# A change to a kernel

A Trainium2 kernel in raw Bass. Each change is traced through the code before it is run; then its result is given, and at the end why.

## The inputs

From the reference program:

~~~python
D_MODEL = 1024
BATCH = 1
SEQ = 256
DEPTH = 2
CHUNK = 64
D_A = D_MODEL // 2
S5_H = 16
S5_G = D_A // S5_H
S5_P = 64
DT_MIN = 1e-3
DT_MAX = 1e-1
D_B = D_MODEL - D_A
POOL_WINDOWS = (2, 4, 8, 16)
POOL_GROUPS = len(POOL_WINDOWS)
POOL_C = D_B // POOL_GROUPS
SB_HEADS = 16
SB_HEAD_DIM = D_MODEL // SB_HEADS
SB_BLOCK = 128
N_EXPERTS = 16
N_EXPERT_GROUPS = 4
EXPERTS_PER_GROUP = N_EXPERTS // N_EXPERT_GROUPS
TOP_K = 2
D_EXPERT = 512
PLE_DIM = 256
DEEPNORM_ALPHA = (2 * DEPTH) ** 0.25
DEEPNORM_BETA = (8 * DEPTH) ** -0.25
LN_EPS = 1e-5
N_EVEN = (DEPTH + 1) // 2
N_ODD = DEPTH // 2
F32 = jnp.float32
DEPTH_2 = 4
N_MIXERS = 3
N_CONV_LAYERS = (DEPTH_2 + 2) // 3
N_LRU_LAYERS = (DEPTH_2 + 1) // 3
N_MLA_LAYERS = DEPTH_2 // 3
CONV_WIDTH = 3
LRU_WIDTH = 1280
LRU_BLOCKS = 10
LRU_BLOCK_W = LRU_WIDTH // LRU_BLOCKS
LRU_CONV_WIDTH = 4
LRU_C = 8.0
MLA_HEADS = 8
Q_LORA_RANK = 384
KV_LORA_RANK = 256
QK_NOPE_DIM = 128
QK_ROPE_DIM = 64
V_HEAD_DIM = 128
Q_BLOCK = 128
def setup_inputs(seed=0):
    out = dict(first_inputs(seed))
    for name, value in second_inputs(seed + 1).items():
        if name != "x":
            out[name + "_2"] = value
    return out
def setup_inputs(seed=0):
    import zlib
    import numpy as np
    out = dict(_drawn_inputs(seed))
    spreads = {}
    factors = {'s5_lambda_re': 8.0,
     's5_c_im': 2.755,
     'lru_conv_b_2': 8.0,
     'lru_gate_a_b_2': 8.0,
     'lru_gate_x_b_2': 8.0,
     'mla_q_norm_2': 8.0,
     'mla_kv_norm_2': 8.0,
     'mla_qn_norm_2': 8.0,
     'mla_qr_norm_2': 8.0,
     'mla_kn_norm_2': 8.0,
     'mla_kr_norm_2': 8.0}
    for name, (base, spread) in spreads.items():
        noise = np.random.default_rng([zlib.crc32(name.encode()), seed]).standard_normal(out[name].shape)
        drawn = base * np.exp(spread * noise) if base else spread * noise
        out[name] = jnp.asarray(drawn.astype(out[name].dtype))
    for name, factor in factors.items():
        out[name] = (out[name] * factor).astype(out[name].dtype)
    return out
~~~

## The kernel

This version passes the check below. Parts that the changes do not touch are left out, as marked.

~~~python
import math
import concourse.bass as bass
import numpy as np
from concourse import mybir
from contextlib import ExitStack
from itertools import groupby
F32 = mybir.dt.float32
F32R = mybir.dt.float32r
BF16 = mybir.dt.bfloat16
I32 = mybir.dt.int32
ACT = mybir.ActivationFunctionType
ALU = mybir.AluOpType
AX = mybir.AxisListType
D = 1024
T = 256
P = 128
KC = D // P
TT = T // P
HALF = D // 2
BLOCKS_PER_TILE = 8
SLAB = 4
SLABS_PER_TILE = BLOCKS_PER_TILE // SLAB
TILE = BLOCKS_PER_TILE * P
RING = 6
LEAD = 4
N_EXPERTS = 16
GROUPS = 4
# ... lines 28 to 33 left out
D_FF = 2816
# ... lines 35 to 38 left out
LRU_CHUNKS = 10
SCRATCH = 13312
# ... lines 41 to 43 left out
STAGES = [("s5",), ("moe", 0), ("sb",), ("moe", 1), ("conv", 0), ("ffn", 0), ("lru",), ("ffn", 1),
# ... lines 45 to 62 left out
    starts, at = [], 0
# ... lines 64 to 69 left out
SIGNALS = {
# ... lines 71 to 82 left out
    "dve": ["step", "start lo", "x", "x_lo", "rms variance", "rstd", "rstd copy", "z", "variance", "c_lo",
            "h", "h_lo", "logits", "groups", "gates", "ple part", "order", "slots", "xg_lo", "y_lo",
            "log mag", "theta", "minus c_im", "rotated", "r", "scanned", "states", "pooled", "pooled lo", "pool out",
            "s5 y", "yg lo", "gated y",
            "k", "v copy", "softplus", "conv c", "conv h", "conv b", "conv out",
# ... lines 88 to 94 stand in the diff
        self.semaphores, self.known = semaphores, known
        self.new, self.count, self.last = {}, {}, None
    def __getitem__(self, name):
        return self.semaphores[name]
    def next(self, name, *index, tile=None):
        self.last = name
        self.count[name] = self.count.get(name, 0) + 1
        self.new[(name,) + index] = self.count[name]
        if tile is not None:
            self.new["tile", tile] = (name, self.count[name])
        return 1
    def at(self, name, *index):
        return self.known[(name,) + index] if self.known else 1
# ... lines 108 to 112 left out
def build(nc, dram, columns, stages, known):
    starts, n_tiles = stream_plan(stages)
    ctx = ExitStack()
    with ctx:
        def sb(name, shape, dtype=F32):
            return ctx.enter_context(nc.sbuf_tensor(name, shape, dtype))
        def sem(name):
            return ctx.enter_context(nc.semaphore(name))
        raw = sb("raw", [P, RING, TILE])
# ... lines 122 to 127 stand in the diff
        c_lo = sb("c_lo", [P, LRU_CHUNKS, T], F32R)
        p_hi = sb("p_hi", [P, 4, T], F32R)
        p_lo = sb("p_lo", [P, 4, T], F32R)
        rw = sb("rw", [P, KC, 2, N_EXPERTS], F32R)
        hidden_buf = sb("hidden_buf", [P, 8, T])
        h1n, silu_h, gated, h = (hidden_buf[:, 2 * i:2 * i + 2, :] for i in range(4))
# ... lines 134 to 137 left out
        var = sb("var", [P, T])
        tmp_r = sb("tmp_r", [P, T])
        tmp_n = sb("tmp_n", [P, T])
        ln_rows = sb("ln_rows", [P, 2, D])
# ... lines 142 to 145 left out
        ones = sb("ones", [P, P])
        order = sb("order", [P, GROUPS], I32)
        with nc.sbuf_tensor("scr", [P, SCRATCH], F32) as scr:
# ... lines 149 to 154 left out
        psum = [ctx.enter_context(nc.psum_tensor(f"bank{i}", [P, 2 * T], F32)) for i in range(8)]
        Q, Y = psum[:4], psum[4:]
        raw_in = [sem(f"raw_in{i}") for i in range(RING)]
        hi_done = sem("hi_done")
        lo_done = sem("lo_done")
        xt_in = sem("xt_in")
        x_in = sem("x_in")
        par_in = sem("par_in")
        p_in = sem("p_in")
        pos_in = sem("pos_in")
        s5_in = sem("s5_in")
# ... lines 166 to 168 left out
        did = {who: Did({name: sem(f"{who}_{name.replace(' ', '_')}") for name in names},
                        known and known[who]) for who, names in SIGNALS.items()}
        pe_did, act_did, dve_did, pool_did = did["pe"], did["act"], did["dve"], did["pool"]
        def region(at, *shape):
            size = math.prod(shape)
            ap = scr[:, at:at + size]
            if len(shape) == 2:
# ... lines 176 to 181 stand in the diff
            return par[:, at:at + n]
        def pair(ap, i):
            return ap[:, 2 * i:2 * i + 2, :]
        def bank(b):
            return b[:, :].rearrange("p (a t) -> p a t", t=T)
# ... lines 187 to 205 left out
        act_at, dve_at, pe_at = Stream(), Stream(), Stream()
        def split_hi(act, tiles=2):
            for n in range(act_at.tile, min(act_at.tile + tiles, n_tiles)):
                act.wait_ge(raw_in[n % RING], 16 * (n // RING + 1))
                if n >= RING:
                    used, count = pe_did.tile(n - RING)
                    act.wait_ge(used, count)
                nc.scalar.activation(w_hi[:, n % RING, :], raw[:, n % RING, :], ACT.Copy).then_inc(hi_done, 1)
                act_at.tile = n + 1
        def split_lo(dve, tiles=2):
            for n in range(dve_at.tile, min(dve_at.tile + tiles, n_tiles)):
                dve.wait_ge(hi_done, n + 1)
                nc.vector.tensor_tensor(w_lo[:, n % RING, :], raw[:, n % RING, :],
                                        w_hi[:, n % RING, :].bitcast(F32), ALU.subtract).then_inc(lo_done, 1)
                dve_at.tile = n + 1
        def lead_of(st):
            return (starts + [n_tiles])[st] + LEAD
        def block_of(t, b):
            s = slice(b * P, (b + 1) * P)
            return w_hi[:, t % RING, s], w_lo[:, t % RING, s]
# ... lines 226 to 228 left out
        def three(out, hi, lo, xh, xl, start, stop, shared=False):
            nc.tensor.matmul(out, hi, xh, start=start, stop=False, skip_group_check=shared)
            nc.tensor.matmul(out, hi, xl, start=False, stop=False, skip_group_check=shared)
            return nc.tensor.matmul(out, lo, xh, start=False, stop=stop, skip_group_check=shared)
# ... lines 233 to 237 left out
        def next_block(pe):
            t, b = divmod(pe_at.block, BLOCKS_PER_TILE)
            if b == 0:
                pe.wait_ge(lo_done, t + 1)
            pe_at.block += 1
            return t, b
        def signal_product(last, result, t, b):
            tile = t if b == BLOCKS_PER_TILE - 1 else None
            if result:
                last.then_inc(pe_did[result[0]], pe_did.next(*result, tile=tile))
            elif tile is not None:
                last.then_inc(pe_did["tile"], pe_did.next("tile", tile=tile))
        def product(pe, n_out, ks, xh, xl, out, fill, ready=None):
# ... lines 251 to 266 left out
        def before(pe, b):
            for who, label in drained.pop(number(b), []):
                pe.wait_ge(did[who][label[0]], did[who].at(*label))
        def after(b, *users):
            drained[number(b)] = list(users)
# ... lines 272 to 278 left out
        def link(engine, who, ins):
            ins.then_inc(did[who]["step"], did[who].next("step"))
            engine.wait_ge(did[who]["step"], did[who].count["step"])
# ... lines 282 to 359 left out
        def close_dve(dve, st):
            assert dve_at.tile == min(lead_of(st + 1), n_tiles), (st, dve_at.tile)
            if stages[st][0] in LN_STAGES:
                for tt in range(TT):
                    for half in range(2):
                        dve.wait_ge(pe_did["y"], pe_did.at("y", st, tt, half))
                        part = x[:, tt, half_of(half)]
                        if stages[st][0] == "moe":
                            ins = nc.vector.tensor_tensor(part, part, Y[2 * tt + half][:, :], ALU.add)
                        else:
                            if st == 0 and tt + half == 0:
                                dve.wait_ge(x_in, 16)
                            ins = nc.vector.scalar_tensor_tensor(part, part, ALPHA, Y[2 * tt + half][:, :], ALU.mult, ALU.add)
# ... lines 373 to 417 left out
        def first_x_act(act):
            for i in range(4):
                nc.scalar.activation(pair(x_hi, i), pair(x_first, i), ACT.Copy).then_inc(
                    act_did["x_hi"], act_did.next("x_hi", -1, i))
# ... lines 422 to 430 left out
        def input_ready(pe, st, tiles=range(TT)):
            def ready(k):
                if st and kind(st) == "raw":
                    if k % 4 == 0:
                        for tt in tiles:
                            pe.wait_ge(dve_did["x_lo"], dve_did.at("x_lo", st - 1, tt, k // 4))
                elif k % 2 == 0:
                    pe.wait_ge(dve_did["x_lo"], dve_did.at("x_lo", st - 1, k // 2))
            return ready
# ... lines 440 to 653 left out
                    mm.then_inc(pe_did["ple"], pe_did.next("ple", st, tt, half, tile=n if tt == TT - 1 else None))
# ... lines 655 to 767 left out
        def router_act(act):
            nc.scalar.activation(rw[:, :, 0, :], column("router_w", 0, KC * N_EXPERTS).rearrange("p (k e) -> p k e", e=N_EXPERTS), ACT.Copy).then_inc(
                act_did["start hi"], act_did.next("start hi", "router"))
        def router_dve(dve):
            dve.wait_ge(act_did["start hi"], act_did.at("start hi", "router"))
            nc.vector.tensor_tensor(rw[:, :, 1, :], column("router_w", 0, KC * N_EXPERTS).rearrange("p (k e) -> p k e", e=N_EXPERTS),
                                    rw[:, :, 0, :].bitcast(F32), ALU.subtract).then_inc(dve_did["start lo"], dve_did.next("start lo", "router"))
# ... lines 775 to 822 left out
            def v(ins):
                link(dve, "dve", ins)
# ... lines 825 to 1096 left out
            def tt(out, a_, b_, op):
                link(dve, "dve", nc.vector.tensor_tensor(out, a_, b_, op))
# ... lines 1099 to 1358 left out
            def fill(name, g, f, first=False):
                b = psum[f % 8]
                product(pe, 2, KC, x_hi, x_lo, lambda n: (b, bank(b)[:, n, :]), lambda n: (name, st, g) if n else None,
                        input_ready(pe, st) if first else None)
                after(b, ("dve", (name, st, g)))
# ... lines 1364 to 1431 left out
            def v(ins):
                link(dve, "dve", ins)
# ... lines 1434 to 1449 left out
            def v(ins):
                link(dve, "dve", ins)
# ... lines 1452 to 1554 left out
        GROUPS_OF_HEADS = {"k0": (3, 2), "k1": (3, 2), "r": (0, 3), "n0": (0, 3), "n1": (0, 3), "v0": (3, 2), "v1": (3, 2)}
# ... lines 1556 to 1778 left out
        def mla_dve(dve, st):
            def v(ins):
                link(dve, "dve", ins)
# ... lines 1782 to 1841 left out
            def normed(g, rows, cols):
                for tt in range(TT):
                    dst = rows[:, tt, cols].rearrange("p (h d) -> p h d", d=ROPE if g == "r" else P)
                    r = head_stat(head_r, g, tt)
                    nc.vector.tensor_tensor(dst, heads_of(head_bank(g, tt), g), r.unsqueeze(2).to_broadcast([P, r.shape[1], dst.shape[2]]), ALU.mult).then_inc(
# ... lines 1847 to 1884 left out
        TILES_S, SPANS, SPAN = 16, 8, 32
        s5_u = region(0, 4, T)
        s5_v = region(1024, 4, T)
        s5_e = [region(2048 + 512 * i, TILES_S, SPAN) for i in range(2)]
        s5_f = [region(3072 + 512 * i, TILES_S, SPAN) for i in range(2)]
        s5_mag = region(4096, 2, 512)
# ... lines 1891 to 1893 left out
        two_tiles = lambda at, step: scr[:, at:at + 2 * step].rearrange("p (n a) -> p n a", n=2)[:, :, 0:512]
        s5_turned = [[two_tiles(11264, 512), two_tiles(12288, 512)], [two_tiles(1024, 512), two_tiles(4096, 1024)]]
        s5_tanh = region(7168, 4, T)
# ... lines 1897 to 1903 stand in the diff
        s5_dt, s5_m, s5_ang, s5_turns, s5_size, s5_sin, s5_cos, s5_tmp = (cols16(small, i) for i in range(8))
# ... lines 1905 to 1915 stand in the diff
                    pe.wait_ge(act_did["uv"], act_did.at("uv", st, p // 4))
                if p == 0:
                    pe.wait_ge(s5_in, 16)
                for s in (2 * p, 2 * p + 1):
                    b = Q[s % 4]
                    before(pe, b)
                    rows = slice(32 * (s % 4), 32 * (s % 4) + 32)
                    for part in range(2):
                        last = nc.tensor.matmul(bank(b)[:, part, :], s5_b[rows, s // 4, part, :], s5_u[rows, s // 4, :],
                                                start=True, stop=True, skip_group_check=True,
                                                tile_position=(32 * (s % 4), 0))
# ... lines 1927 to 1989 stand in the diff
                    last = nc.scalar.activation(c_hi[:, 4 + 2 * i + n, :], sums[n][:, 2 * i + n, :], ACT.Copy)
                last.then_inc(act_did["pooled hi"], act_did.next("pooled hi", st, i))
            act.wait_ge(pe_did["pooled"], pe_did.at("pooled", st, 1))
            for i in range(2):
# ... lines 1994 to 2006 stand in the diff
                    act_did["glu"], act_did.next("glu", st, i))
            for i in range(2):
                act.wait_ge(dve_did["gated y"], dve_did.at("gated y", st, i))
                nc.scalar.activation(pair(c_hi, i), pair(s5_out, i), ACT.Copy, scale=0.5).then_inc(
                    act_did["c_hi"], act_did.next("c_hi", st, i))
            split_hi(act, lead_of(st + 1) - act_at.tile)
        def complex_times(v, out, a_, b_, t, conjugate=False):
            tt = nc.vector.tensor_tensor
            tt(t[0], a_[0], b_[0], ALU.mult)
            tt(t[1], a_[1], b_[1], ALU.mult)
            tt(t[2], a_[0], b_[1], ALU.mult)
            v(tt(t[3], a_[1], b_[0], ALU.mult))
            tt(out[0], t[0], t[1], ALU.add if conjugate else ALU.subtract)
            v(tt(out[1], t[3], t[2], ALU.subtract if conjugate else ALU.add))
        lam_re, lam_im = column("lam_re", 0, 16), column("lam_im", 0, 16)
        tt, stt, ts = nc.vector.tensor_tensor, nc.vector.scalar_tensor_tensor, nc.vector.tensor_scalar
        s5_k = carry.rearrange("p (a to fr s) -> p a to fr s", a=2, to=2, fr=2)
        def s5_angles_dve(dve, st):
            def v(ins):
                link(dve, "dve", ins)
            dve.wait_ge(s5_par_in, 16)
            dve.wait_ge(act_did["dt"], act_did.at("dt", st))
            tt(s5_m, lam_re, s5_dt, ALU.mult).then_inc(dve_did["log mag"], dve_did.next("log mag", st))
# ... lines 2030 to 2035 left out
        def s5_powers_dve(dve, st):
            def v(ins):
                link(dve, "dve", ins)
# ... lines 2039 to 2041 left out
            dve.wait_ge(act_did["mag"], act_did.at("mag", st))
# ... lines 2043 to 2045 left out
            v(ts(s5_num, lb_re, -1.0, None, ALU.add))
            complex_times(v, (f_re, f_im), (s5_num, lb_im), (lam_re, lam_im), (s5_dt, s5_turns, s5_size, s5_tmp), conjugate=True)
            v(tt(f_re, f_re, s5_den, ALU.mult))
# ... lines 2049 to 2055 stand in the diff
            at = [t[:, 0:16 * n].rearrange("p (s j) -> p s j", j=n) for t in s5_t]
            complex_times(v, [e[:, :, m + 1:m + 1 + n] for e in s5_e], [e[:, :, 1:1 + n] for e in s5_e],
                          [e[:, :, m:m + 1].to_broadcast([P, TILES_S, n]) for e in s5_e], at)
# ... lines 2059 to 2089 stand in the diff
                    s = 2 * p + n
                    dve.wait_ge(pe_did["drive"], pe_did.at("drive", st, s))
                    drive = bank(Q[s % 4]).rearrange("p q (c j) -> p q c j", j=SPAN)
                    for out, f, in ((by_f, s5_f[0]), (by_fi, s5_f[1])):
                        last = tt(out[:, n, :].rearrange("p (q c j) -> p q c j", q=2, j=SPAN), drive,
# ... lines 2095 to 2109 stand in the diff
                    if c == SPANS - 1:
                        ins.then_inc(dve_did["scanned"], dve_did.next("scanned", st, half))
# ... lines 2112 to 2173 stand in the diff
                    dve_did["gated y"], dve_did.next("gated y", st, i))
            for i in range(2):
# ... lines 2176 to 2185 stand in the diff
                w, dst, g = 2 ** level, sums[level % 2], slice(level, 4)
                nc.gpsimd.tensor_copy(dst[:, g, 0:w], src[:, g, 0:w])
                v(nc.gpsimd.tensor_tensor(dst[:, g, w:], src[:, g, w:], src[:, g, 0:T - w], ALU.add))
                src = dst
            count = column("pool_count", 0, 64).rearrange("p (g t) -> p g t", t=16)
# ... lines 2191 to 2209 stand in the diff
            expert_at = {}
            for st, s in enumerate(stages):
                if s[0] == "moe":
                    n = starts[st] + MOE_FIRST
                    for u in range(N_EXPERTS + 1):
                        parts = [(u, part) for part in range(8)] if u < N_EXPERTS else []
# ... lines 2216 to 2218 left out
            sp.dma_start(x_first, dram["xt"]).then_inc(xt_in, 16)
            for n in range(n_tiles):
                if n >= RING:
                    sp.wait_ge(lo_done, n - RING + 1)
# ... lines 2223 to 2225 left out
                else:
                    if at == (0, 0):
                        sp.wait_ge(dve_did["order"], dve_did.at("order", st))
                        first = [sp.value_load(order[0:1, pos:pos + 1]) for pos in range(GROUPS)]
                    u, part = at
                    source = dram["stream"][bass.DynSlice(first[u // 4] + (starts[st] + MOE_FIRST + EXPERT_TILES * (u % 4) + part), 1)].rearrange("a p n -> (a p) n")
                sp.dma_start(raw[:, n % RING, :], source).then_inc(raw_in[n % RING], 16)
            for tt in range(TT):
                for half in range(2):
                    sp.wait_ge(dve_did["x"], dve_did.at("x", len(stages) - 1, tt, half))
                    sp.dma_start(dram["out"][:, tt, half_of(half)], x[:, tt, half_of(half)]).then_inc(out_done, 16)
# ... lines 2237 to 2256 stand in the diff
            act.dma_start(par[:, 0:early], dram["par"][:, 0:early]).then_inc(s5_par_in, 16)
# ... lines 2258 to 2272 stand in the diff
                    s5_act(act, st)
                if s[0] == "moe":
# ... lines 2275 to 2289 left out
        def _(dve):
# ... lines 2291 to 2306 stand in the diff
                    s5_dve(dve, st)
# ... lines 2308 to 2323 left out
        def _(pe):
            pe.wait_ge(pool_did["ones"], pool_did.at("ones"))
# ... lines 2326 to 2344 left out
def blocks(w):
    k, n = w.shape
    return w.reshape(k // P, P, n // P, P).transpose(2, 0, 1, 3).reshape(-1, P, P)
def chunks(v):
    return np.ascontiguousarray(v.reshape(-1, P).T)
def slabs(w):
    k, n = w.shape
    return w.reshape(k // P, P, n // P, P).transpose(0, 2, 1, 3).reshape(-1, P, P)
def ffn_slabs(w1, w3, w2, widths):
    out, at = [], 0
# ... lines 2355 to 2372 left out
    columns, at = {}, 0
# ... lines 2374 to 2378 left out
def kernel(**inputs):
# ... lines 2380 to 2437 left out
    for stage in STAGES:
        kind = stage[0]
        if kind == "ffn":
            w = a["ffn_w_gu_2"][stage[1]]
            parts = ffn_slabs(w[:, :D_FF], w[:, D_FF:], a["ffn_w_down_2"][stage[1]], unit_widths())
        elif kind == "moe":
            proj, gate = a["ple_w_proj"][stage[1]], a["ple_w_gate"][stage[1]]
            parts = [slabs(proj[:, :HALF]), slabs(proj[:, HALF:]), slabs(gate[:, :HALF]), slabs(gate[:, HALF:])]
            for e in range(N_EXPERTS):
                w1, w3, w2 = (a[n][stage[1]][e] for n in ("moe_w1", "moe_w3", "moe_w2"))
# ... lines 2448 to 2455 stand in the diff
            parts = [blocks(w[:, :2 * D]), v, slabs(a["sb_w_out"][0])]
        elif kind == "conv":
            w = a["conv_w_in_2"][stage[1]].reshape(D, 3, 4, 2 * P)
            parts = [blocks(w[:, j, i]) for i in range(4) for j in (1, 2, 0)] + [slabs(a["conv_w_out_2"][stage[1]])]
        elif kind == "lru":
            w = blocks(a["lru_w_in_2"][0])
            inner = np.stack([a["lru_gate_a_w_2"][0].reshape(5, 2, P, P), a["lru_gate_x_w_2"][0].reshape(5, 2, P, P)], 1)
            parts = [w[80:], w[:16], inner.reshape(-1, P, P), w[16:80], slabs(a["lru_w_out_2"][0])]
        elif kind == "mla":
            w = a["mla_w_down_2"][0]
            q_rope, kv_ = np.concatenate([w[:, :384], w[:, 640:], w[:, 640:]], 1), w[:, 384:640]
            parts = []
# ... lines 2468 to 2477 left out
    _, n_tiles = stream_plan(STAGES)
# ... lines 2479 to 2493 left out
        dram = {name: nc.dram_tensor(f"in_{name}", v.shape, mybir.dt.from_np(v.dtype), kind="ExternalInput").ap()
                for name, v in arrays.items()}
        dram["out"] = nc.dram_tensor("out_x", (P, TT, D), F32, kind="ExternalOutput").ap()
        return nc, build(nc, dram, columns, STAGES, known)
    _, known = program(None)
# ... lines 2499 to 2502 left out
~~~

## The check

Each version is built for the chip and then run in the instruction-level simulator with its race detector on. The run must end, and the outputs must be finite and agree with the reference within bounds. A version can fail by a data race, a semaphore race, a deadlock, NaN or inf, wrong values, a read of memory that it has not written, or a refusal by the build. The simulator fills memory that was never written with NaN and refuses most reads of bytes that still belong to an earlier tile. The race detector takes semaphore waits and drains, with what follows from them, as order. Queue order serves between TensorE's matmuls and transposes, except in the row-tile case below; on another engine it does not order a compute instruction's write after an earlier compute instruction's read, whatever the distance. It also counts as data races, when nothing orders them, two engines on one PSUM bank and 32-partition quadrant, reads included; two matmuls from different row tiles of one tiling mode into one bank and quadrant; and two Pool instructions in which different Q7 cores both read or both write the same 16 partitions, the cores being counted from each operand's start partition. A wait on an engine's compute instruction covers its earlier compute instructions. Most reads of SBUF or PSUM bytes last written under another tensor's name are refused, padding included.

## Change 1, to the kernel above

~~~diff
--- before.py
+++ after.py
@@ -88,7 +88,7 @@
             "rec", "convolved", "gated", "inner lo", "gate", "half bias", "log a", "minus b2",
             "latent", "latent variance", "latent lo", "angle", "head variance", "normed", "rope",
             "turned copy", "minus max", "probabilities"],
-    "pool": ["step", "ones", "window sums", "states"],
+    "pool": ["step", "ones", "window sums"],
 }
 class Did:
     def __init__(self, semaphores, known):
@@ -122,6 +122,8 @@
         w_hi = sb("w_hi", [P, RING, TILE], F32R)
         w_lo = sb("w_lo", [P, RING, TILE], F32R)
         x = sb("x", [P, TT, D])
+        with nc.sbuf_tensor("x_room", [P, 2 * KC * T], F32) as x_room:
+            pass
         x_hi = sb("x_hi", [P, KC, T], F32R)
         x_lo = sb("x_lo", [P, KC, T], F32R)
         c_hi = sb("c_hi", [P, LRU_CHUNKS, T], F32R)
@@ -176,6 +178,8 @@
                 return ap.rearrange("p (a b) -> p a b", b=shape[1])
             if len(shape) == 3:
                 return ap.rearrange("p (a b c) -> p a b c", b=shape[1], c=shape[2])
+            if len(shape) == 4:
+                return ap.rearrange("p (a b c d) -> p a b c d", b=shape[1], c=shape[2], d=shape[3])
             return ap
         def column(name, i=0, n=1):
             at = columns[name] + i
@@ -1897,7 +1901,11 @@
         s5_out = region(8192, 4, T)
         sums = [hidden_buf[:, 0:4, :], hidden_buf[:, 4:8, :]]
         s5_r = scr[:, 7168:11264].rearrange("p (c q s j) -> p q s c j", c=SPANS, q=2, s=8)
-        s5_s = [[h1n, silu_h, gated, h], [region(11264 + 512 * i, 2, T) for i in range(4)]]
+        in_room = lambda at: x_room[:, at:at + 512].rearrange("p (a t) -> p a t", t=T)
+        s5_s = [[in_room(512 * i) for i in range(4)], [in_room(2048 + 512 * i) for i in range(4)],
+                [region(11264 + 512 * i, 2, T) for i in range(4)], [h1n, silu_h, gated, h]]
+        s5_moved = region(11264, 8, 2, 3, 8)
+        ple_raw = ln_rows[:, :, :].rearrange("p a d -> p (a d)")[:, 0:4 * T].rearrange("p (a t) -> p a t", t=T)
         spans = lambda ap: ap.rearrange("p s (c j) -> p s c j", j=SPAN)
         def cols16(buf, i, n=1):
             return buf[:, 16 * i:16 * (i + n)]
@@ -1905,11 +1913,14 @@
         lb_re, lb_im, s5_den, s5_num, f_re, f_im, s5_t2, e32_re, e32_im = (cols16(rstd, i) for i in range(9))
         minus_c_im = [tmp_r, tmp_n]
         carry = rstd[:, 192:256]
-        s5_y_bank = [Y[0], Q[0]]
+        S5_FILLS = (0, 2, 3, 1)
+        S5_POOL_TILES = (4, 14)
+        def s5_y_bank(c):
+            return (Y[0], Y[0], Q[0], Q[3])[c]
         def s5_pe(pe, st):
-            product(pe, 8, KC, x_hi, x_lo, lambda n: (Y[n // 2], bank(Y[n // 2])[:, n % 2, :]),
-                    lambda n: ("uv", st, n // 2) if n % 2 else None, input_ready(pe, st))
-            for f in range(4):
+            def fill(f):
+                product(pe, 2, KC, x_hi, x_lo, lambda n: (Y[f], bank(Y[f])[:, n, :]),
+                        lambda n: ("uv", st, f) if n else None, input_ready(pe, st) if f == 0 else None)
                 after(Y[f], ("act", ("uv", st, f)))
             def drive(p):
                 if p in (0, 4):
@@ -1927,63 +1938,95 @@
                     last.then_inc(pe_did["drive"], pe_did.next("drive", st, s))
                     after(b, ("dve", ("rotated", st, s)))
             def read_out(p):
-                b = s5_y_bank[p // 4]
-                if p % 4 == 0:
+                b = s5_y_bank(p // 2)
+                if p in (0, 4, 6):
                     before(pe, b)
                     if p == 0:
                         pe.wait_ge(dve_did["minus c_im"], dve_did.at("minus c_im", st))
                 pe.wait_ge(dve_did["states"], dve_did.at("states", st, p))
-                pe.wait_ge(pool_did["states"], pool_did.at("states", st, p))
                 for n in range(2):
                     s = 2 * p + n
                     rows = slice(32 * (s % 4), 32 * (s % 4) + 32)
                     minus = minus_c_im[s // 8][:, 32 * (s % 8):32 * (s % 8) + 32]
                     for q, c in enumerate((s5_c[0][:, s, :], s5_c[0][:, s, :], s5_c[1][:, s, :], minus)):
-                        last = nc.tensor.matmul(bank(b)[rows, p // 2 % 2, :], c, s5_s[p % 2][q][:, n, :],
+                        last = nc.tensor.matmul(bank(b)[rows, p // 2 % 2, :], c, s5_s[p % 4][q][:, n, :],
                                                 start=(q == 0), stop=(q == 3), skip_group_check=True,
                                                 tile_position=(0, 32 * (s % 4)))
                 last.then_inc(pe_did["read out"], pe_did.next("read out", st, p))
-            for p in range(6):
-                drive(p)
-            for n in range(4):
-                pe.wait_ge(dve_did["pooled lo"], dve_did.at("pooled lo", st, n // 2))
-                t, b = next_block(pe)
-                hi, lo = block_of(t, b)
-                if n % 2 == 0:
-                    before(pe, Y[2 + n // 2])
-                last = three(bank(Y[2 + n // 2])[:, n % 2, :], hi, lo, c_hi[:, 4 + n, :], c_lo[:, 4 + n, :], True, True)
-                if n % 2:
-                    last.then_inc(pe_did["pooled"], pe_did.next("pooled", st, n // 2))
-                    after(Y[2 + n // 2], ("dve", ("pool out", st, n // 2)))
-            for p in range(4):
-                read_out(p)
+            def pooled():
+                for n in range(4):
+                    pe.wait_ge(dve_did["pooled lo"], dve_did.at("pooled lo", st, n // 2))
+                    t, b = next_block(pe)
+                    hi, lo = block_of(t, b)
+                    if n % 2 == 0:
+                        before(pe, Y[2 + n // 2])
+                    last = three(bank(Y[2 + n // 2])[:, n % 2, :], hi, lo, c_hi[:, 4 + n, :], c_lo[:, 4 + n, :], True, True)
+                    if n % 2:
+                        last.then_inc(pe_did["pooled"], pe_did.next("pooled", st, n // 2))
+                        after(Y[2 + n // 2], ("dve", ("pool out", st, n // 2)))
+            def glu(ks):
+                for k in ks:
+                    if k in (0, 2, 3):
+                        pe.wait_ge(dve_did["yg lo"], dve_did.at("yg lo", st, k))
+                for n in range(4):
+                    b = Q[1 + n // 2]
+                    for k in ks:
+                        t, place = next_block(pe)
+                        hi, lo = block_of(t, place)
+                        if k == 0 and n % 2 == 0:
+                            before(pe, b)
+                        last = three(bank(b)[:, n % 2, :], hi, lo, c_hi[:, k, :], c_lo[:, k, :],
+                                     k == 0 and n % 2 == 0, k == 3, shared=True)
+                        signal_product(last, ("glu", st, n // 2) if k == 3 and n % 2 else None, t, place)
+            fill(0)
+            drive(0)
+            drive(1)
+            fill(2)
+            drive(2)
+            fill(3)
+            drive(3)
+            fill(1)
+            drive(4)
+            drive(5)
+            read_out(0)
+            read_out(1)
+            pooled()
+            read_out(2)
+            drive(6)
+            drive(7)
+            read_out(3)
             after(Y[0], ("dve", ("s5 y", st, 0)))
-            for p in range(6, 8):
-                drive(p)
             outer_pe(pe, st, range(4, KC), 4, 3)
+            glu((0, 1))
             for p in range(4, 8):
                 read_out(p)
-            after(Q[0], ("dve", ("s5 y", st, 1)))
-            product(pe, 4, 4, c_hi, c_lo, lambda n: (Q[1 + n // 2], bank(Q[1 + n // 2])[:, n % 2, :]),
-                    lambda n: ("glu", st, n // 2) if n % 2 else None,
-                    lambda k: pe.wait_ge(dve_did["yg lo"], dve_did.at("yg lo", st, k // 2)))
+            after(Q[0], ("dve", ("s5 y", st, 2)))
+            after(Q[3], ("dve", ("s5 y", st, 3)))
+            glu((2,))
+            glu((3,))
             for i in range(2):
                 after(Q[1 + i], ("act", ("glu", st, i)))
             outer_pe(pe, st, range(4), 4, 3)
         def s5_setup_act(act, st):
             act.wait_ge(s5_par_in, 16)
             nc.scalar.activation(s5_dt, column("log_dt", 0, 16), ACT.Exp).then_inc(act_did["dt"], act_did.next("dt", st))
+            act.wait_ge(xt_in, 16)
+            first_x_act(act)
             act.wait_ge(dve_did["log mag"], dve_did.at("log mag", st))
             nc.scalar.activation(s5_m, s5_m, ACT.Exp).then_inc(act_did["mag"], act_did.next("mag", st))
             act.wait_ge(dve_did["theta"], dve_did.at("theta", st))
             sine_act(act, s5_ang, s5_size, s5_sin, s5_cos, ("sine", st))
         def s5_act(act, st):
-            split_hi(act)
-            for f in range(4):
-                split_hi(act)
+            for f in S5_FILLS:
+                split_hi(act, 1)
                 act.wait_ge(pe_did["uv"], pe_did.at("uv", st, f))
                 nc.scalar.activation(pair((s5_u, s5_v)[f // 2], f % 2), bank(Y[f]), ACT.Copy).then_inc(
                     act_did["uv"], act_did.next("uv", st, f))
+                split_hi(act, 1)
+            act.wait_ge(par_in, 16)
+            router_act(act)
+            act.wait_ge(p_in, 16)
+            nc.scalar.activation(p_hi[:, :, :], ple_raw, ACT.Copy, scale=0.5).then_inc(act_did["start hi"], act_did.next("start hi", "p"))
             for i in range(2):
                 act.wait_ge(dve_did["pooled"], dve_did.at("pooled", st, 3))
                 for n in range(2):
@@ -1994,13 +2037,16 @@
                 act.wait_ge(dve_did["pool out"], dve_did.at("pool out", st, i))
                 nc.scalar.activation(pair(c_hi, 2 + i), pair(s5_v, i), ACT.Copy).then_inc(
                     act_did["c_hi"], act_did.next("c_hi", st, 2 + i))
-            for i in range(2):
-                if i:
-                    split_hi(act)
-                act.wait_ge(dve_did["s5 y"], dve_did.at("s5 y", st, i))
-                link(act, "act", nc.scalar.activation(pair(s5_u, i), pair(s5_u, i), ACT.Gelu_apprx_tanh))
-                nc.scalar.activation(pair(c_hi, i), pair(s5_u, i), ACT.Copy).then_inc(
-                    act_did["yg hi"], act_did.next("yg hi", st, i))
+            def gelu(c, n):
+                act.wait_ge(dve_did["s5 y"], dve_did.at("s5 y", st, c))
+                link(act, "act", nc.scalar.activation(s5_u[:, c:c + n, :], s5_u[:, c:c + n, :], ACT.Gelu_apprx_tanh))
+                nc.scalar.activation(c_hi[:, c:c + n, :], s5_u[:, c:c + n, :], ACT.Copy).then_inc(
+                    act_did["yg hi"], act_did.next("yg hi", st, c))
+            gelu(0, 2)
+            for _ in range(5):
+                split_hi(act, 1)
+            gelu(2, 1)
+            gelu(3, 1)
             for i in range(2):
                 act.wait_ge(pe_did["glu"], pe_did.at("glu", st, i))
                 nc.scalar.activation(pair(s5_tanh, i), bank(Q[1 + i]), ACT.Tanh, scale=0.5).then_inc(
@@ -2049,7 +2095,10 @@
             v(tt(f_im, f_im, s5_den, ALU.mult))
             nc.vector.tensor_copy(s5_e[0][:, :, 1], s5_cos)
             v(ts(s5_e[1][:, :, 1], s5_sin, -1.0, None, ALU.mult))
-            for m in (1, 2, 4, 8):
+            for m in (1, 2):
+                double(v, m)
+            split_lo(dve, 1)
+            for m in (4, 8):
                 double(v, m)
         def double(v, m):
             n = min(m, SPAN - 1 - m)
@@ -2059,31 +2108,13 @@
         def s5_dve(dve, st):
             def v(ins):
                 link(dve, "dve", ins)
-            split_lo(dve)
             double(v, 16)
-            complex_times(v, (e32_re, e32_im), [e[:, :, 16] for e in s5_e], [e[:, :, 16] for e in s5_e],
-                          (s5_dt, s5_turns, s5_size, s5_tmp))
+            split_lo(dve, 1)
             over_j = lambda ap: ap.unsqueeze(2).to_broadcast([P, TILES_S, SPAN])
             complex_times(v, s5_f, (over_j(f_re), over_j(f_im)), s5_e,
                           [t.rearrange("p (s j) -> p s j", j=SPAN) for t in s5_t])
+            split_lo(dve, 1)
             k = s5_k
-            by_half = lambda ap: ap.rearrange("p (a s) -> p a s", a=2)
-            for to, fr, e in ((0, 0, e32_re), (1, 1, e32_re), (0, 1, e32_im)):
-                last = tt(k[:, :, to, fr, :], by_half(e), by_half(s5_m), ALU.mult)
-            v(stt(k[:, :, 1, 0, :], by_half(e32_im), -1.0, by_half(s5_m), ALU.mult, ALU.mult))
-            split_lo(dve)
-            mag = s5_mag.rearrange("p a (q s j) -> p a q s j", q=2, s=8)
-            for half in range(2):
-                for q in range(2):
-                    last = nc.vector.tensor_copy(mag[:, half, q, :, :], s5_m[:, 8 * half:8 * half + 8].unsqueeze(2).to_broadcast([P, 8, SPAN]))
-            v(last)
-            v(nc.vector.memset(s5_mag.rearrange("p a (n j) -> p (a n) j", j=SPAN)[:, :, 0:1], 0.0))
-            dve.wait_ge(s5_in, 16)
-            for half in range(2):
-                last = ts(minus_c_im[half][:, :], scr[:, 6656 + 256 * half:6912 + 256 * half], -1.0, None, ALU.mult)
-            last.then_inc(dve_did["minus c_im"], dve_did.next("minus c_im", st))
-            split_lo(dve)
-            split_lo(dve)
             def rotate(p):
                 by_f, by_fi = s5_turned[p // 4]
                 for n in range(2):
@@ -2095,15 +2126,14 @@
                                   f[:, s, :].unsqueeze(1).unsqueeze(1).to_broadcast([P, 2, SPANS, SPAN]), ALU.mult)
                     last.then_inc(dve_did["rotated"], dve_did.next("rotated", st, s))
                 dve.wait_ge(dve_did["rotated"], dve_did.at("rotated", st, 2 * p + 1))
-                if p >= 4:
-                    dve.wait_ge(pool_did["states"], pool_did.at("states", st, p - 4))
                 tiles = slice(2 * (p % 4), 2 * (p % 4) + 2)
                 re, im = ([spans(by[:, :, T * part:T * part + T]) for by in (by_f, by_fi)] for part in range(2))
                 tt(s5_r[:, 0, tiles], re[0], im[1], ALU.subtract)
                 tt(s5_r[:, 1, tiles], im[0], re[1], ALU.add).then_inc(dve_did["r"], dve_did.next("r", st, p))
                 dve.wait_ge(dve_did["r"], dve_did.at("r", st, p))
             def scan(half):
-                moved = var[:, 0:32].rearrange("p (to fr s) -> p to fr s", to=2, fr=2)
+                of_span = s5_r.rearrange("p q s c j -> p q c s j")[:, :, :, :, 0]
+                v(nc.vector.tensor_copy(s5_moved[:, 1:, :, 2, :].rearrange("p c q s -> p q c s"), of_span[:, :, 1:, :]))
                 for c in range(SPANS):
                     flat = scr[:, 7168 + 512 * c:7168 + 512 * (c + 1)]
                     ins = nc.vector.tensor_tensor_scan(flat, s5_mag[:, half, :], flat, 0.0, ALU.mult, ALU.add)
@@ -2112,62 +2142,88 @@
                         dve.wait_ge(dve_did["scanned"], dve_did.at("scanned", st, half))
                     else:
                         v(ins)
-                        v(tt(moved, k[:, half], s5_r[:, :, :, c, SPAN - 1].unsqueeze(1).to_broadcast([P, 2, 2, 8]), ALU.mult))
-                        first = s5_r[:, :, :, c + 1, 0]
-                        v(tt(first, first, moved[:, :, 0, :], ALU.add))
-                        v(tt(first, first, moved[:, :, 1, :], ALU.add))
+                        moved = s5_moved[:, c + 1, :, :, :]
+                        v(tt(moved[:, :, 0:2, :], k[:, half], s5_r[:, :, :, c, SPAN - 1].unsqueeze(1).to_broadcast([P, 2, 2, 8]), ALU.mult))
+                        v(nc.vector.tensor_reduce(s5_r[:, :, :, c + 1, 0], moved.rearrange("p q f s -> p q s f"), AX.X, ALU.add))
             def states(p):
-                if p == 0:
+                if p == 3:
                     dve.wait_ge(act_did["pooled hi"], act_did.at("pooled hi", st, 1))
                     dve.wait_ge(dve_did["pooled lo"], dve_did.at("pooled lo", st, 1))
-                if p >= 2:
-                    dve.wait_ge(pe_did["read out"], pe_did.at("read out", st, p - 2))
+                if p >= 4:
+                    dve.wait_ge(pe_did["read out"], pe_did.at("read out", st, p - 4))
                 tiles = slice(2 * (p % 4), 2 * (p % 4) + 2)
                 er, ei = (e[:, 2 * p:2 * p + 2, :].unsqueeze(2).to_broadcast([P, 2, SPANS, SPAN]) for e in s5_e)
-                tt(spans(s5_s[p % 2][0]), s5_r[:, 0, tiles], er, ALU.mult)
-                tt(spans(s5_s[p % 2][1]), s5_r[:, 1, tiles], ei, ALU.mult).then_inc(
-                    dve_did["states"], dve_did.next("states", st, p))
-            def add_skip(i):
-                dve.wait_ge(pe_did["read out"], pe_did.at("read out", st, 4 * i + 3))
-                for c in (2 * i, 2 * i + 1):
-                    last = stt(s5_u[:, c, :], s5_u[:, c, :], column("s5_d", c), bank(s5_y_bank[i])[:, c % 2, :], ALU.mult, ALU.add)
-                last.then_inc(dve_did["s5 y"], dve_did.next("s5 y", st, i))
+                re, im = s5_r[:, 0, tiles], s5_r[:, 1, tiles]
+                for out, r, e in zip(s5_s[p % 4], (re, im, re, im), (er, ei, ei, er)):
+                    last = tt(spans(out), r, e, ALU.mult)
+                last.then_inc(dve_did["states"], dve_did.next("states", st, p))
+            def add_skip(c, n):
+                dve.wait_ge(pe_did["read out"], pe_did.at("read out", st, 2 * (c + n) - 1))
+                for c_ in range(c, c + n):
+                    last = stt(s5_u[:, c_, :], s5_u[:, c_, :], column("s5_d", c_), bank(s5_y_bank(c_))[:, c_ % 2, :], ALU.mult, ALU.add)
+                last.then_inc(dve_did["s5 y"], dve_did.next("s5 y", st, c))
+            def yg_lo(c, n):
+                dve.wait_ge(act_did["yg hi"], act_did.at("yg hi", st, c))
+                tt(c_lo[:, c:c + n, :], s5_u[:, c:c + n, :], c_hi[:, c:c + n, :].bitcast(F32), ALU.subtract).then_inc(
+                    dve_did["yg lo"], dve_did.next("yg lo", st, c))
             for p in range(4):
                 rotate(p)
+            complex_times(v, (e32_re, e32_im), [e[:, :, 16] for e in s5_e], [e[:, :, 16] for e in s5_e],
+                          (s5_dt, s5_turns, s5_size, s5_tmp))
+            by_half = lambda ap: ap.rearrange("p (a s) -> p a s", a=2)
+            for to, fr, e in ((0, 0, e32_re), (1, 1, e32_re), (0, 1, e32_im)):
+                last = tt(k[:, :, to, fr, :], by_half(e), by_half(s5_m), ALU.mult)
+            v(stt(k[:, :, 1, 0, :], by_half(e32_im), -1.0, by_half(s5_m), ALU.mult, ALU.mult))
+            mag = s5_mag.rearrange("p a (q s j) -> p a q s j", q=2, s=8)
+            for half in range(2):
+                for q in range(2):
+                    last = nc.vector.tensor_copy(mag[:, half, q, :, :], s5_m[:, 8 * half:8 * half + 8].unsqueeze(2).to_broadcast([P, 8, SPAN]))
+            v(last)
+            v(nc.vector.memset(s5_mag.rearrange("p a (n j) -> p (a n) j", j=SPAN)[:, :, 0:1], 0.0))
+            dve.wait_ge(s5_in, 16)
+            for half in range(2):
+                last = ts(minus_c_im[half][:, :], scr[:, 6656 + 256 * half:6912 + 256 * half], -1.0, None, ALU.mult)
+            last.then_inc(dve_did["minus c_im"], dve_did.next("minus c_im", st))
+            scan(0)
             dve.wait_ge(pool_did["window sums"], pool_did.at("window sums", st))
             for g in range(4):
                 w = 2 ** (g + 1)
                 stt(sums[g % 2][:, g, :], sums[g % 2][:, g, :], 1.0 / w, s5_v[:, g, :], ALU.mult, ALU.subtract).then_inc(
                     dve_did["pooled"], dve_did.next("pooled", st, g))
-            scan(0)
-            split_lo(dve)
+            states(0)
             for i in range(2):
                 dve.wait_ge(act_did["pooled hi"], act_did.at("pooled hi", st, i))
                 for n in range(2):
                     g = 2 * i + n
                     last = tt(c_lo[:, 4 + g, :], sums[n][:, g, :], c_hi[:, 4 + g, :].bitcast(F32), ALU.subtract)
                 last.then_inc(dve_did["pooled lo"], dve_did.next("pooled lo", st, i))
-            for p in range(4):
+            for p in range(1, 4):
                 states(p)
             for p in range(4, 8):
                 rotate(p)
+            dve.wait_ge(par_in, 16)
             for i in range(2):
                 dve.wait_ge(pe_did["pooled"], pe_did.at("pooled", st, i))
                 tt(pair(s5_v, i), bank(Y[2 + i]), over_tokens(column("pool_scale", 2 * i, 2)), ALU.mult).then_inc(
                     dve_did["pool out"], dve_did.next("pool out", st, i))
-            add_skip(0)
+            add_skip(0, 2)
             for i in range(2):
                 rest_of_c(dve, st, 2 + i, pair(s5_v, i))
+            yg_lo(0, 2)
             scan(1)
             for p in range(4, 8):
                 states(p)
-            split_lo(dve)
-            for i in range(2):
-                if i:
-                    add_skip(1)
-                dve.wait_ge(act_did["yg hi"], act_did.at("yg hi", st, i))
-                tt(pair(c_lo, i), pair(s5_u, i), pair(c_hi, i).bitcast(F32), ALU.subtract).then_inc(
-                    dve_did["yg lo"], dve_did.next("yg lo", st, i))
+            add_skip(2, 1)
+            dve.wait_ge(lo_done, S5_POOL_TILES[1])
+            dve_at.tile = S5_POOL_TILES[1]
+            split_lo(dve, 1)
+            yg_lo(2, 1)
+            dve.wait_ge(act_did["start hi"], act_did.at("start hi", "p"))
+            nc.vector.scalar_tensor_tensor(p_lo[:, :, :], ple_raw, 0.5, p_hi[:, :, :].bitcast(F32), ALU.mult, ALU.subtract).then_inc(
+                dve_did["start lo"], dve_did.next("start lo", "p"))
+            add_skip(3, 1)
+            yg_lo(3, 1)
+            split_lo(dve, 1)
             for i in range(2):
                 dve.wait_ge(act_did["glu"], act_did.at("glu", st, i))
                 stt(pair(s5_out, i), pair(s5_tanh, i), 1.0, pair(s5_u, i), ALU.add, ALU.mult).then_inc(
@@ -2176,10 +2232,21 @@
                 dve.wait_ge(act_did["c_hi"], act_did.at("c_hi", st, i))
                 stt(pair(c_lo, i), pair(s5_out, i), 0.5, pair(c_hi, i).bitcast(F32), ALU.mult, ALU.subtract).then_inc(
                     dve_did["c_lo"], dve_did.next("c_lo", st, i))
+            split_lo(dve, 1)
+            router_dve(dve)
             split_lo(dve, lead_of(st + 1) - dve_at.tile)
         def s5_pool(pool, st):
             def v(ins):
                 link(pool, "pool", ins)
+            def split_lo_pool(tiles):
+                for n in tiles:
+                    pool.wait_ge(hi_done, n + 1)
+                    nc.gpsimd.tensor_tensor(w_lo[:, n % RING, :], raw[:, n % RING, :], w_hi[:, n % RING, :].bitcast(F32),
+                                            ALU.subtract).then_inc(lo_done, 1)
+            first, end = S5_POOL_TILES
+            pool.wait_ge(lo_done, first)
+            split_lo_pool(range(first, first + 6))
+            pool.wait_ge(par_in, 16)
             pool.wait_ge(act_did["uv"], act_did.at("uv", st, 3))
             src = s5_v
             for level in range(4):
@@ -2191,19 +2258,10 @@
             for g in range(4):
                 last = nc.gpsimd.tensor_tensor(sums[g % 2][:, g, 0:16], sums[g % 2][:, g, 0:16], count[:, g, :], ALU.mult)
             last.then_inc(pool_did["window sums"], pool_did.next("window sums", st))
-            for p in range(8):
-                if p % 4 == 0:
-                    pool.wait_ge(dve_did["scanned"], dve_did.at("scanned", st, p // 4))
-                if p == 0:
-                    pool.wait_ge(act_did["pooled hi"], act_did.at("pooled hi", st, 1))
-                    pool.wait_ge(dve_did["pooled lo"], dve_did.at("pooled lo", st, 1))
-                if p >= 2:
-                    pool.wait_ge(pe_did["read out"], pe_did.at("read out", st, p - 2))
-                tiles = slice(2 * (p % 4), 2 * (p % 4) + 2)
-                er, ei = (e[:, 2 * p:2 * p + 2, :].unsqueeze(2).to_broadcast([P, 2, SPANS, SPAN]) for e in s5_e)
-                nc.gpsimd.tensor_tensor(spans(s5_s[p % 2][2]), s5_r[:, 0, tiles], ei, ALU.mult)
-                nc.gpsimd.tensor_tensor(spans(s5_s[p % 2][3]), s5_r[:, 1, tiles], er, ALU.mult).then_inc(
-                    pool_did["states"], pool_did.next("states", st, p))
+            pool.dma_start(x[:, :, :], dram["x"]).then_inc(x_in, 16)
+            pool.wait_ge(dve_did["rotated"], dve_did.at("rotated", st, 8))
+            split_lo_pool(range(first + 6, end))
+            pool.wait_ge(dve_did["start lo"], dve_did.at("start lo", "p"))
         block = ctx.enter_context(nc.Block())
         @block.sync
         def _(sp):
@@ -2237,20 +2295,19 @@
             sp.wait_ge(out_done, 64)
         @block.gpsimd
         def _(pool):
-            pool.dma_start(region(0, 4, T), dram["ple"]).then_inc(p_in, 16)
             pool.dma_start(scr[:, 5120:7168], dram["s5"]).then_inc(s5_in, 16)
+            pool.dma_start(ple_raw, dram["ple"]).then_inc(p_in, 16)
             pool.dma_start(positions[:, :], dram["positions"]).then_inc(pos_in, 16)
             nc.gpsimd.memset(ones[:, :], 1.0).then_inc(pool_did["ones"], pool_did.next("ones"))
-            pool.dma_start(x[:, :, :], dram["x"]).then_inc(x_in, 16)
             rows = 0
             for st, s in enumerate(stages):
+                if s[0] == "s5":
+                    s5_pool(pool, st)
                 if s[0] in LN_STAGES:
                     if rows:
                         pool.wait_ge(dve_did["x"], dve_did.at("x", st - 1, TT - 1, 1))
                     pool.dma_start(ln_rows[:, :, :].rearrange("p a d -> p (a d)"), dram["ln"][rows:rows + 1, :].to_broadcast([P, 2 * D])).then_inc(ln_in, 16)
                     rows += 1
-                if s[0] == "s5":
-                    s5_pool(pool, st)
         @block.scalar
         def _(act):
             early = columns["mix_norm"]
@@ -2258,15 +2315,9 @@
             act.dma_start(par[:, early:], dram["par"][:, early:]).then_inc(par_in, 16)
             if stages[0][0] == "s5":
                 s5_setup_act(act, 0)
-            act.wait_ge(xt_in, 16)
-            first_x_act(act)
             split_hi(act)
             split_hi(act)
-            act.wait_ge(p_in, 16)
-            nc.scalar.activation(p_hi[:, :, :], region(0, 4, T), ACT.Copy, scale=0.5).then_inc(act_did["start hi"], act_did.next("start hi", "p"))
-            act.wait_ge(par_in, 16)
-            router_act(act)
-            act.wait_ge(dve_did["start lo"], dve_did.at("start lo", "p"))
+            split_hi(act)
             for st, s in enumerate(stages):
                 settle(act, "act")
                 if s[0] == "s5":
@@ -2291,16 +2342,10 @@
             if stages[0][0] == "s5":
                 s5_angles_dve(dve, 0)
             dve.wait_ge(xt_in, 16)
-            dve.wait_ge(par_in, 16)
             first_x_dve(dve)
+            split_lo(dve, 1)
             if stages[0][0] == "s5":
                 s5_powers_dve(dve, 0)
-            split_lo(dve)
-            split_lo(dve)
-            dve.wait_ge(act_did["start hi"], act_did.at("start hi", "p"))
-            nc.vector.scalar_tensor_tensor(p_lo[:, :, :], region(0, 4, T), 0.5, p_hi[:, :, :].bitcast(F32), ALU.mult, ALU.subtract).then_inc(
-                dve_did["start lo"], dve_did.next("start lo", "p"))
-            router_dve(dve)
             for st, s in enumerate(stages):
                 settle(dve, "dve")
                 if s[0] == "s5":
@@ -2448,8 +2493,10 @@
                 parts += [slabs(w1), slabs(w3), slabs(w2[:, :HALF]), slabs(w2[:, HALF:])]
         elif kind == "s5":
             w = a["ab_w_out"][0]
-            parts = [blocks(a["ab_w_in"][0])] + [blocks(w_) for w_ in a["pool_w"][0]]
-            parts += [slabs(w[512:]), blocks(a["s5_w_glu"][0]), slabs(w[:512])]
+            w_in = blocks(a["ab_w_in"][0]).reshape(4, 16, P, P)
+            glu = blocks(a["s5_w_glu"][0]).reshape(4, 4, P, P)
+            parts = [w_in[f] for f in (0, 2, 3, 1)] + [blocks(w_) for w_ in a["pool_w"][0]]
+            parts += [slabs(w[512:]), glu[:, :2].reshape(-1, P, P), glu[:, 2], glu[:, 3], slabs(w[:512])]
         elif kind == "sb":
             w = a["sb_w_qkv"][0]
             v = w[:, 2 * D:].reshape(KC, P, 2, 4, P).transpose(2, 0, 3, 1, 4).reshape(-1, P, P)
~~~

### Trace

1. The diff in order.
   - SIGNALS drops the Pool signal "states".
   - `x_room` ([P, 4096] F32) is opened and closed just before `x_hi` and `x_lo`; `region` takes 4-D shapes.
   - `s5_s` becomes four sets: two in `x_room`, one at scr 11264, one in `hidden_buf`. `s5_moved` and `ple_raw` (in `ln_rows`) are new.
   - `s5_pe` interleaves fills 0, 2, 3, 1 with drives, spreads read-outs over Y[0], Q[0], Q[3], and splits the glu product.
   - `s5_act` copies uv in the new order; `first_x_act`, router and ple work move.
   - `s5_dve` computes all four state products, places `states(0)` early, and reorders scans, skips and splits.
   - `s5_pool` splits tiles 4 to 13 on `lo_done`, loads x, and drops its state products.
   - The engine bodies move the DMAs and start-up calls; host weights are reordered to match.

2. `lo_done` now has two incrementers. DVE splits one tile after `first_x_dve`, one in `s5_powers_dve` and two in `s5_dve`: tiles 0 to 3. Pool waits `lo_done` >= 4 and then splits 4..9 and 10..13. DVE next increments only after `dve.wait_ge(lo_done, S5_POOL_TILES[1])`, which is 14. The two engines' increments are therefore ordered.

3. Does the split pipeline block? ACT has done tiles 0..5 before the stage, then takes two per fill: 6, 7 around fill 0, then 8, 9, then 10, 11, then 12, 13. Tile 12 waits PE tile 6 and tile 13 waits PE tile 7. The host order `w_in[f] for f in (0, 2, 3, 1)`, 16 blocks each, gives fill 0 tiles 0, 1; fill 2 tiles 2, 3; fill 3 tiles 4, 5; fill 1 tiles 6, 7. Pool's first batch needs `hi_done` up to 10, which needs only PE tile 3. No cycle appears. The second batch waits "rotated" 8, which needs drive(4), on PE after fill(1); DVE reaches it without Pool's splits of tiles 10 to 13, because `fill(1)` ends with tile 7.

4. PSUM. read_out 0..3 use Y[0] after `before` waits uv 0. read_out(4) takes Q[0] and read_out(6) takes Q[3], each with `before` waiting the last "rotated" on that bank. The glu product uses Q[1] and Q[2]. Matmuls of one read-out differ by column tile, `(0, 32 * (s % 4))`, not row tile. No conflict is found.

5. `ple_raw` in `ln_rows`: ACT reads it for p_hi and DVE for p_lo. Pool ends the stage with `pool.wait_ge(dve_did["start lo"], ...)` before the `ln_rows` DMA, and DVE's p_lo itself follows ACT's "start hi". Closed.

6. `s5_moved` is 8*2*3*8 = 384 floats at 11264, over `s5_turned[0][0]`. The last `rotate(3)` waits its own "r", so the turned reads are finished. `states(2)` overwrites the area, but each reduce in `scan` is linked by `v`. Slot 2 of spans 1 to 7 is filled by the first copy, slots 0:2 by the product, and only these spans are reduced, so nothing unwritten is reduced.

7. `s5_s[3]` is `hidden_buf`, the same bytes as `sums`. `states(3)` waits "pooled hi" 1 and "pooled lo" 1, the last readers. `rotate(4)` overwrites s5_v at 1024 through `s5_turned[1]`; Pool's window reads precede "window sums", already waited, and DVE's own reads precede its later waited signals.

8. `x_room` has 2*KC*T = 4096 floats and closes at once, so `x_hi` (2048 floats) and `x_lo` (2048) take those bytes. This is the same opened-and-closed idiom, and the name says as much. Set 0, `in_room(512 * i)` for i = 0..3, covers floats 0..2047, exactly all of `x_hi`. Set 1 covers `x_lo`. The state matmuls read under the name `x_room`, written under that name, so the names agree.

9. Who last reads `x_hi` in this stage? Each `fill(f)` is `product(pe, 2, KC, x_hi, x_lo, ...)`; the last on PE is `fill(1)`, after `drive(3)` and before `drive(4)`. Must every write to set 0 wait for it?

10. Waits on DVE before `states(0)`, from `rotate(0)` on:
    - `rotate(0)` to `rotate(3)` wait "drive" up to s = 7, signalled by `drive(3)`, which PE issues before `fill(1)`.
    - `s5_in` is a DMA.
    - `scan(0)` waits only on DVE's own signals.
    - `pool_did["window sums"]` carries Pool's waits: `lo_done` 4, `hi_done` up to 10, `par_in`, and uv for f = 3.

    In ACT's order (0, 2, 3, 1) uv f = 3 has count 3, and uv f = 1 has count 4. So Pool's wait covers fill 3 (PE tile 5) and not fill 1.

11. Does `states(0)` itself wait? `if p == 3:` and `if p >= 4:` both fail at p = 0, so it writes `tt(spans(out), r, e, ALU.mult)` four times with no wait. The first DVE wait that covers fill 1 is `act_did["pooled hi"]` i = 0, since ACT issues it after the uv copy of f = 1. That wait stands after `states(0)`. `states(1)`, on `x_lo`'s bytes, comes after it and is covered.

12. Could a reverse path close it? PE's `fill(1)` waits `lo_done` 7 and 8 from Pool, an order of Pool before PE. Nothing makes DVE wait for PE's tile 6 or 7: ACT's splits of 12 and 13 wait those, but Pool needs only `hi_done` 10 before "window sums". The left-out lines of `rotate` sit before `states(0)`, but the drives they wait are printed. The Trainium skill's architecture overview says engines run in parallel and synchronise only through semaphores, so nothing orders DVE's write after PE's read.

13. The rest: `rotate(4)` waits "rotated" 9, which covers the state reads of `s5_r` before rewriting it; `states(4)` to `states(7)` wait "read out" p - 4. The reordered "start hi" and "start lo" counts are looked up by label. These hold.

14. Forecast: one fault stands. DVE's `states(0)` writes all of `x_hi`'s bytes through `x_room` while PE's `fill(1)` may still read `x_hi`. The detector judges by order, so it should report it even where timing would keep the values right. No deadlock or bad read precedes it. The remaining doubt is whether `x_room` really shares `x_hi`'s bytes.

Verdict before the run: it fails with a data race (chance of passing: 7 in 100).

### Result

The version failed with a data race.

~~~text
RaceCondition: Single-core race (core 0)
WRITE(x_room) without proper synchronization with prior op READ(x_hi) which is PE instruction #187, but this WRITE is only synchronized with PE instructions through #160.
Prior Instruction I-12381 :  PE Matmult out=[dt.float32@bank5_set+256:[[512, 128], [1, 256]]] in=[dt.float32r@x_hi_set:[[2048, 128], [1, 256]], dt.float32r@w_lo_set+1024:[[6144, 128], [1, 128]]] start_tensor_calc=False stop_tensor_calc=False tile_size=(128, 128) tile_position=(0, 0) 
Current Instruction I-8304 : DVE TensorTensor out=[dt.float32@x_room_set:[[4096, 128], [1, 512]]] in=[dt.float32@scr_set+7168:[[13312, 128], [32, 2], [512, 8], [1, 32]], dt.float32@scr_set+2048:[[13312, 128], [32, 2], [0, 8], [1, 32]]] op=AluOpType.mult 
~~~

## Trying a fix

Steps 9 to 11 found this fault: PE instruction #187 is a `fill(1)` matmul reading `x_hi`, and DVE is synchronised only through #160 when `states(0)` writes `x_room`. That write needs a wait on "uv" for f = 1, whose count follows the whole fill.

~~~diff
--- before.py
+++ after.py
@@ -2147,4 +2147,6 @@
                         v(nc.vector.tensor_reduce(s5_r[:, :, :, c + 1, 0], moved.rearrange("p q f s -> p q s f"), AX.X, ALU.add))
             def states(p):
+                if p == 0:
+                    dve.wait_ge(pe_did["uv"], pe_did.at("uv", st, 1))
                 if p == 3:
                     dve.wait_ge(act_did["pooled hi"], act_did.at("pooled hi", st, 1))
~~~

The label ("uv", st, 1) is PE's fourth "uv" increment, placed on the last matmul of `fill(1)`, so the wait covers every read of `x_hi` and `x_lo` in the stage. `fill(1)` needs tiles 6 and 7, which Pool splits once DVE has raised `lo_done` to 4, and DVE has done that before `states(0)`; no cycle arises. The new risk is a second fault in the later, reordered half that the first one hid. Chance of passing: 84 in 100.

The patched version passed the check.

The run confirms that the wait on "uv" for f = 1 removes the race and that nothing else fails the check; the patched version was not run on a chip. The patch cures the fault: one wait for the last fill, before the first write to `x_room`. It gives up only the overlap of `states(0)` with `fill(1)`. The interleaved fills, the four state sets and Pool's splits all stay.

## Why change 1 failed

The deciding rule is in the Trainium skill's architecture overview: engines run in parallel, and unsynchronised access to the same memory is a real hazard. The bytes are shared, so a chip could multiply overwritten inputs; the failing version was not run on one.

Before the change the state products went to `hidden_buf` and to scr from 11264, never to the bytes of `x_hi`, and `s5_pe` issued the whole uv product before its first drive.

The trace in hindsight. Steps 8 to 11 decided it, and they hold. An aside in step 12 is wrong: no line of `rotate` is left out, since its whole body stands in the listing and the diff, and its only wait on PE is on "drive". The doubt in step 14, whether `x_room` shares the bytes of `x_hi`, is settled by the message. The forecast that no deadlock or bad read stood beside the race agrees with the run of the patched version, which passed with one wait added.

To carry over. When a change puts new buffers over a tensor's bytes, or moves that tensor's last reader on another engine, list every wait before the first write and check that one reaches the reader that is now last, directly or through another engine, and not merely an earlier one of the same kind.
